# A change to a kernel

A Trainium2 kernel in Tile. Each change is traced through the code before it is run; then its result is given, and at the end why.

## The inputs

From the reference program:

~~~python
D_MODEL = 1024
BATCH = 1
SEQ = 512
DEPTH = 1
CHUNK = 64
Q_BLOCK = 128
EPS = 1e-6
N_BRANCHES = 4
BRANCH_WIDTH = D_MODEL // 4
HEADS = 4
HEAD_DIM = BRANCH_WIDTH // HEADS
D_FF = 4 * D_MODEL
DN_DK = HEAD_DIM
DN_DV = HEAD_DIM
CONV_K = 4
MLA_NOPE = HEAD_DIM
MLA_ROPE = HEAD_DIM // 2
MLA_V = HEAD_DIM
MLA_Q_LORA = D_MODEL // 4
MLA_KV_LORA = D_MODEL // 8
ROPE_THETA = 10000.0
GLA_DK = HEAD_DIM // 2
GLA_DV = HEAD_DIM
GLA_RANK = 16
GLA_TAU = 16.0
FOX_DH = HEAD_DIM
IN_SIZES = (
    HEADS * (2 * DN_DK + DN_DV), HEADS * DN_DV, HEADS, HEADS,
    MLA_Q_LORA, MLA_KV_LORA, MLA_ROPE,
    HEADS * GLA_DK, HEADS * GLA_DK, HEADS * GLA_DV, HEADS * GLA_DV, GLA_RANK,
    HEADS * FOX_DH, HEADS * FOX_DH, HEADS * FOX_DH, HEADS,
)
IN_WIDTH = sum(IN_SIZES)
kernel_name = 'hybrid_gated_parallel_mixer_block'
_drawn_inputs = setup_inputs
def setup_inputs(seed: int = 0) -> dict:
    key = jax.random.key(seed)
    ks = jax.random.split(key, 24)
    L, D, f32 = DEPTH, D_MODEL, jnp.float32
    def nrm(i, shape, scale):
        return jax.random.normal(ks[i], shape, f32) * scale
    def gain(i, shape):
        return 1.0 + 0.1 * jax.random.normal(ks[i], shape, f32)
    conv_width = HEADS * (2 * DN_DK + DN_DV)
    dt = jnp.exp(jax.random.uniform(ks[7], (L, HEADS), f32, math.log(1e-3), math.log(1e-1)))
    return {
        'x': nrm(0, (BATCH, SEQ, D), 1.0),
        'norm_mix_pre': gain(1, (L, D)),
        'norm_mix_post': gain(2, (L, D)),
        'norm_mlp_pre': gain(3, (L, D)),
        'norm_mlp_post': gain(4, (L, D)),
        'w_in': nrm(5, (L, D, IN_WIDTH), D ** -0.5),
        'dn_conv': nrm(8, (L, CONV_K, conv_width), CONV_K ** -0.5),
        'dn_a_log': jnp.log(jax.random.uniform(ks[6], (L, HEADS), f32, 1.0, 16.0)),
        'dn_dt_bias': dt + jnp.log(-jnp.expm1(-dt)),
        'dn_norm': gain(9, (L, DN_DV)),
        'mla_q_norm': gain(10, (L, MLA_Q_LORA)),
        'mla_w_q_up': nrm(11, (L, MLA_Q_LORA, HEADS * (MLA_NOPE + MLA_ROPE)), MLA_Q_LORA ** -0.5),
        'mla_kv_norm': gain(12, (L, MLA_KV_LORA)),
        'mla_w_kv_up': nrm(13, (L, MLA_KV_LORA, HEADS * (MLA_NOPE + MLA_V)), MLA_KV_LORA ** -0.5),
        'gla_w_gate_up': nrm(14, (L, GLA_RANK, HEADS * GLA_DK), GLA_RANK ** -0.5),
        'gla_gate_bias': nrm(15, (L, HEADS * GLA_DK), 0.1),
        'gla_norm': gain(16, (L, GLA_DV)),
        'fox_f_bias': jax.random.uniform(ks[17], (L, HEADS), f32, 1.0, 3.0),
        'w_branch_up': nrm(18, (L, N_BRANCHES, BRANCH_WIDTH, D), BRANCH_WIDTH ** -0.5),
        'w_gate': nrm(19, (L, N_BRANCHES, D, D), D ** -0.5),
        'b_gate': nrm(20, (L, N_BRANCHES, D), 0.1),
        'w_out': nrm(21, (L, D, D), D ** -0.5),
        'w_mlp_in': nrm(22, (L, D, D_FF), D ** -0.5),
        'w_mlp_out': nrm(23, (L, D_FF, D), D_FF ** -0.5),
    }
def setup_inputs(seed=0):
    import zlib
    import numpy as np
    out = dict(_drawn_inputs(seed))
    spreads = {}
    factors = {'mla_q_norm': 4.922,
     'mla_kv_norm': 3.642,
     'gla_gate_bias': 9.902,
     'dn_norm': 3.928,
     'gla_w_gate_up': 4.146,
     'gla_norm': 3.641,
     'fox_f_bias': 24.096}
    for name, (base, spread) in spreads.items():
        noise = np.random.default_rng([zlib.crc32(name.encode()), seed]).standard_normal(out[name].shape)
        drawn = base * np.exp(spread * noise) if base else spread * noise
        out[name] = jnp.asarray(drawn.astype(out[name].dtype))
    for name, factor in factors.items():
        out[name] = (out[name] * factor).astype(out[name].dtype)
    return out
~~~

## The kernel

This version passes the check below. Parts that the changes do not touch are left out, as marked.

~~~python
import math
from contextlib import ExitStack
import concourse.bass as bass
import concourse.tile as tile
from concourse import mybir
from concourse._compat import with_exitstack
F32 = mybir.dt.float32
F32R = mybir.dt.float32r
I32 = mybir.dt.int32
AF = mybir.ActivationFunctionType
ALU = mybir.AluOpType
AX = mybir.AxisListType
PSUM = bass.MemoryType.PSUM
P = 128
D = 1024
S = 512
KD = D // P
NT = S // P
H = 4
C = 64
NCH = S // C
DFF = 4 * D
EPS = 1e-6
NEG = -1.0e30
DN_Q, DN_Z, DN_B, DN_A = 0, 768, 1024, 1028
M_CQ, M_CKV, M_KPE = 1032, 1288, 1416
G_Q, G_K, G_V, G_G, G_LR = 1448, 1576, 1704, 1960, 2216
X_Q, X_K, X_V, X_F = 2232, 2488, 2744, 3000
_CO = {}
# ... lines 30 to 41 stand in the diff
    import numpy as np
    c = np.zeros((P, NCONST), np.float32)
    def put(name, a):
        o, w = _CO[name]
        c[:, o:o + w] = a
    i = np.arange(P)
    s, q = i[:, None], i[None, :]
    same = (s // C) == (q // C)
    put("ident", np.eye(P))
    put("maskA", np.where(same & (q > s), 0.0, NEG))
    put("maskQ", np.where(same & (q >= s), 0.0, NEG))
    put("maskF", np.where(q <= s, 0.0, NEG))
    put("maskM", np.where((q // C) <= (s // C), 0.0, NEG))
    put("off16", (s // 16) != (q // 16))
# ... lines 56 to 72 left out
    rowc = np.zeros((P, 4), np.float32)
    rowc[96:100, 0] = -1.0
    rowc[100:104, 0] = 1.0
    rowc[104:108, 0] = -1.0
    rowc[0:4, 1] = -math.log(8.0)
    rowc[:, 2] = EPS
    put("rowc", rowc)
    t = np.arange(S)
    dm = np.zeros((P, S), np.float32)
    dm[:] = (t % C != 0)[None, :]
    dm[96:100] = 1.0
    dm[104:108] = 0.0
    put("dmask", dm)
    inv = 1.0 / (np.float32(10000.0) ** (np.arange(0, 32, 2, dtype=np.float32) / np.float32(32)))
    ang = t.astype(np.float32)[None, :] * inv.astype(np.float32)[:, None]
# ... lines 88 to 113 stand in the diff
    pe, dve, act, pool, sp = nc.tensor, nc.vector, nc.scalar, nc.gpsimd, nc.sync
    dbg = dbg or {}
    def mark(name):
        if "marks" in dbg:
            dbg["marks"].append((int(nc.next_id()), name))
    def dump(name, ap):
        if name in dbg:
            sp.dma_start(out=dbg[name], in_=ap)
    const = ctx.enter_context(tc.tile_pool(name="const", bufs=1))
    wpool = ctx.enter_context(tc.tile_pool(name="wpool", bufs=1))
    big = ctx.enter_context(tc.tile_pool(name="big", bufs=1))
    small = ctx.enter_context(tc.tile_pool(name="small", bufs=1))
    psp = ctx.enter_context(tc.tile_pool(name="psp", bufs=1, space=PSUM))
    def ps_acc():
        return psp.tile([P, 512], F32, name="acc", tag="acc", bufs=3)
    def ps_sm():
        return psp.tile([P, 512], F32, name="sm", tag="sm", bufs=5)
    def big_tile(name, dt):
        return big.tile([P, KD, S], dt, name=name, tag="big", bufs=2)
    def tiny(name, cols=1):
        return small.tile([P, cols], F32, name=name, tag=f"tiny{cols}", bufs=8)
    def split(hi, lo, src, hi_src=None):
        act.copy(out=hi, in_=src)
# ... lines 137 to 143 stand in the diff
    xs = []
    for t in range(NT):
# ... lines 146 to 155 stand in the diff
    pool.dma_start(out=vrow[V_QN:V_QN + 2], in_=vr(I["mla_q_norm"][0]))
    pool.dma_start(out=vrow[V_KN:V_KN + 1], in_=I["mla_kv_norm"])
    pool.dma_start(out=vrow[V_GB:V_GB + 1], in_=I["gla_gate_bias"])
    for e in range(2):
        pool.dma_start(out=vrow[V_DN:V_DN + 1, C * e:C * e + C], in_=I["dn_norm"])
        pool.dma_start(out=vrow[V_GN:V_GN + 1, C * e:C * e + C], in_=I["gla_norm"])
    rowb = const.tile([P, 4], F32, name="rowb")
    pool.memset(rowb, 0.0)
    colv = lambda a: a.rearrange("l h -> h l")
# ... lines 165 to 182 stand in the diff
    vec = lambda r: vecs[:, r:r + 1]
    vecn = lambda r: vneg[:, r:r + 1]
    w_in = I["w_in"][0]
    def raw_tile():
        return wpool.tile([P, 1024], F32, name="raw", tag="raw", bufs=4)
    def raw_cols(w, c0):
        rv = raw_tile().rearrange("p (k c) -> p k c", k=KD)
        sp.dma_start(out=rv, in_=w.rearrange("(k p) c -> p k c", p=P)[:, :, c0:c0 + P])
        return rv
    def w_split(rv):
        hi = wpool.tile([P, 1024], F32R, name="whi", tag="whi", bufs=3)
        lo = wpool.tile([P, 1024], F32R, name="wlo", tag="wlo", bufs=3)
        shape = rv.shape
        n = 1
        for d in shape[1:]:
            n *= d
        if len(shape) == 3:
            hv = hi[:, 0:n].rearrange("p (k c) -> p k c", k=shape[1])
            lv = lo[:, 0:n].rearrange("p (k c) -> p k c", k=shape[1])
        else:
            hv, lv = hi[:, 0:n], lo[:, 0:n]
        split(hv, lv, rv)
        return hv, lv
    def stat_tiles(w, c0, ncol):
        for c in range(c0, c0 + ncol, P):
            yield w_split(raw_cols(w, c))
# ... lines 209 to 212 left out
    def proj(wt, rh, rl, sl=slice(0, S)):
        ps = ps_acc()
        hi, lo = wt
        for k in range(KD):
            mm3(ps[:, sl], hi[:, k], lo[:, k], rh[:, k, sl], rl[:, k, sl], k == 0, k == KD - 1)
        return ps
    hh = big_tile("hh", F32R)
    hl = big_tile("hl", F32R)
# ... lines 221 to 225 left out
    def transpose_norm(src, dh, dl, t, gain_row, scratch):
        ssq = tiny("ssq")
        hb = scratch.tile([P, D], F32, name="hb", tag="hb", bufs=3)
        act.activation(out=hb, in_=src, func=AF.Square, accum_out=ssq)
        r = rms_cols(ssq, D, "rstd")
        dve.tensor_scalar(out=hb, in0=src, scalar1=r, scalar2=None, op0=ALU.mult)
        for g in range(2):
            ps = ps_sm()
            for k in range(4):
                kk = g * 4 + k
                pe.transpose(out=ps[:, k * P:(k + 1) * P], in_=hb[:, kk * P:(kk + 1) * P], identity=ident)
            for k in range(4):
                kk = g * 4 + k
                ts = slice(t * P, (t + 1) * P)
                act.activation(out=dh[:, kk, ts], in_=ps[:, k * P:(k + 1) * P], func=AF.Copy, scale=vec(gain_row + kk))
# ... lines 241 to 274 stand in the diff
            rv = raw_tile().rearrange("p (k c) -> p k c", k=4)
            sp.dma_start(out=rv, in_=w_in.rearrange("(k p) c -> p k c", p=P)[:, 4 * a:4 * a + 4, c0:c0 + 256])
            ws.append(w_split(rv))
        for t in range(NT):
            ps = ps_acc()
            for k in range(KD):
                hi, lo = ws[k // 4]
                ts = slice(t * P, (t + 1) * P)
                mm3(ps[:, 0:256], hh[:, k, ts], hl[:, k, ts], hi[:, k % 4], lo[:, k % 4], k == 0, k == KD - 1)
            act.copy(out=vtok[g][:, t], in_=ps[:, 0:256])
    def silu(dst, src):
        sg = tmp("sg")
        act.activation(out=sg, in_=src, func=AF.Exp, scale=-1.0)
        act.activation(out=sg, in_=sg, func=AF.Ln, bias=1.0)
        act.activation(out=sg, in_=sg, func=AF.Exp, scale=-1.0)
        dve.tensor_tensor(out=dst, in0=src, in1=sg, op=ALU.mult)
    def softplus(dst, z, rows):
        e, l, m = tmp("sp_e")[rows], tmp("sp_l")[rows], tmp("sp_m")[rows]
        act.activation(out=e, in_=z, func=AF.Abs)
        act.activation(out=e, in_=e, func=AF.Exp, scale=-1.0)
        act.activation(out=l, in_=e, func=AF.Ln, bias=1.0)
        dve.tensor_scalar(out=m, in0=e, scalar1=-0.25, scalar2=1.0 / 3.0, op0=ALU.mult, op1=ALU.add)
        dve.tensor_tensor(out=m, in0=m, in1=e, op=ALU.mult)
        dve.scalar_tensor_tensor(out=m, in0=m, scalar=-0.5, in1=e, op0=ALU.add, op1=ALU.mult)
        dve.scalar_tensor_tensor(out=m, in0=m, scalar=1.0, in1=e, op0=ALU.add, op1=ALU.mult)
        dve.tensor_scalar(out=e, in0=e, scalar1=1.0 / 32.0, scalar2=None, op0=ALU.is_lt)
        dve.copy_predicated(out=l, mask=e.bitcast(I32), data=m)
        dve.scalar_tensor_tensor(out=dst, in0=z, scalar=0.0, in1=l, op0=ALU.max, op1=ALU.add)
    mark("dnproj")
# ... lines 304 to 318 stand in the diff
    wv = w_in.rearrange("(k p) c -> p k c", p=P)
    for dst, src, n in ((0, M_KPE, 32), (32, M_KPE + 16, 16), (48, M_KPE, 16), (64, G_LR, 16),
                        (96, X_F, 4), (100, DN_A, 4), (104, DN_B, 4)):
# ... lines 322 to 341 stand in the diff
                      in0=gch[:, :, C - 1:C].broadcast_to([32, NCH, C]), in1=gch, op=ALU.subtract)
    ps = ps_sm()
    for m in range(4):
        sq = tmp("sq")
        act.activation(out=sq, in_=qkvT[m], func=AF.Square)
        pe.matmul(out=ps[0:32], lhsT=cv("ind", 32 * m, 32 * m + 32), rhs=sq, start=m == 0, stop=m == 3)
    act.activation(out=RF[0:32], in_=ps[0:32], func=AF.Ln, bias=eps_col[0:32])
    dve.tensor_scalar(out=RF[0:32], in0=RF[0:32], scalar1=-0.5,
                      scalar2=cst[0:32, _CO["rowc"][0] + 1:_CO["rowc"][0] + 2], op0=ALU.mult, op1=ALU.add)
    act.copy(out=RS[0:32], in_=RF[0:32])
    dve.tensor_tensor(out=RS[32:64], in0=RF[0:32], in1=RS[0:32].bitcast(F32), op=ALU.subtract)
    act.copy(out=RS[R9], in_=RF[R9])
    dve.tensor_tensor(out=RS[64:96], in0=RF[R9], in1=RS[R9].bitcast(F32), op=ALU.subtract)
    dump("RF", RF)
    mark("cols")
    cols = br.tile([P, NT, 16], F32, name="cols")
    ps = ps_sm()
    for j in range(NT):
        pe.matmul(out=ps[:, 16 * j:16 * j + 16], lhsT=RF[:, j * P:(j + 1) * P], rhs=cv("selcol"),
                  start=j == 0, stop=j == NT - 1, skip_group_check=True)
    pv = ps[:, 0:16 * NT].rearrange("p (j c) -> p j c", c=16)
    dve.tensor_copy(out=cols[:, :, 0:4], in_=pv[:, :, 0:4])
    act.activation(out=cols[:, :, 4:16], in_=pv[:, :, 4:16], func=AF.Exp)
# ... lines 365 to 378 stand in the diff
            dve.scalar_tensor_tensor(out=w_[:, js], in0=ps[:, js], scalar=cols[:, j, h:h + 1], in1=cv(mask),
                                     op0=ALU.add, op1=ALU.add)
        act.activation(out=w_, in_=w_, func=AF.Exp)
        p, r = h // 2, slice(C * (h % 2), C * (h % 2) + C)
        ps2 = ps_sm()
        for j in range(NT):
            js = slice(j * P, (j + 1) * P)
            pe.matmul(out=ps2[:, js], lhsT=qkvT[2 + p][r, js], rhs=qkvT[rhs_i + p][r, js], start=j == 0,
                      stop=j == NT - 1, skip_group_check=True)
        dve.tensor_tensor(out=dst, in0=ps2, in1=w_, op=ALU.mult)
    dram = ctx.enter_context(tc.tile_pool(name="dram", bufs=1, space=bass.MemoryType.DRAM))
    d_a = dram.tile([8, 16, 16, 16], F32, name="d_a")
    d_x = dram.tile([2, 8, 16, 16, 16], F32, name="d_x")
    QK = []
    ATs = br.tile([P, H * NT, P], F32, name="ATs")
    XD = [br.tile([P, H * NT, P], F32, name=f"XD{z}") for z in range(2)]
    for z in range(2):
        pool.memset(XD[z], 0.0)
# ... lines 397 to 403 stand in the diff
    mark("inv16")
    zat = tmp("zat").rearrange("p (z s c) -> p z s c", z=2, s=16)
    za, zt = zat[:, 0], zat[:, 1]
    zx = tmp("zx").rearrange("p (z s c) -> p z s c", z=2, s=16)
    sp.dma_start(out=za, in_=d_a.rearrange("b g s c -> (b g) s c"))
    z0 = zx[:, 0]
    dve.memset(z0, 0.0)
    dve.memset(z0.rearrange("p s c -> p (s c)")[:, 0:256:17], 1.0)
    for c in range(15, 0, -1):
        w_ = 16 - c
        dve.tensor_tensor(out=zt[:, 0:c, 0:w_], in0=za[:, 0:c, c:c + 1].broadcast_to([P, c, w_]),
                          in1=z0[:, c:c + 1, c:16].broadcast_to([P, c, w_]), op=ALU.mult)
        dve.tensor_tensor(out=z0[:, 0:c, c:16], in0=z0[:, 0:c, c:16], in1=zt[:, 0:c, 0:w_], op=ALU.subtract)
    dve.tensor_copy(out=zx[:, 1], in_=z0.rearrange("p s c -> p c s"))
    sp.dma_start(out=d_x.rearrange("z b g s c -> (b g) z (s c)"), in_=zx.rearrange("p z s c -> p z (s c)"))
    for z in (1, 0):
        for b in range(8):
            bs = slice(16 * b, 16 * b + 16)
            sp.dma_start(out=XD[z][bs, :, bs], in_=d_x[z, b].rearrange("g s c -> s g c"))
# ... lines 423 to 436 stand in the diff
    kbg, vb = qkvT[2:4], qkvT[4:6]
    ktl = [slot("ktl", "ktl", 2) for _ in range(2)]
    for src, outs in ((kbg, ((kbg, 4), (ktl, 12))), (vb, ((vb, 8),))):
        for p in range(2):
            ps = ps_sm()
            for j in range(NT):
                pe.transpose(out=ps[:, j * P:(j + 1) * P], in_=src[p][:, j * P:(j + 1) * P], identity=ident)
            for lst, c0 in outs:
                dve.tensor_tensor(
                    out=lst[p].rearrange("p (j e c) -> p j e c", j=NT, e=2),
                    in0=ps.rearrange("p (j e c) -> p j e c", j=NT, e=2),
                    in1=cols[:, :, c0 + 2 * p:c0 + 2 * p + 2].unsqueeze(3).broadcast_to([P, NT, 2, C]),
                    op=ALU.mult)
    mark("horner")
    wT = []
    for h in range(H):
        x16, y = flat(XD[0], h), flat(XD[1], h)
        ps = ps_sm()
# ... lines 455 to 470 left out
        ps = ps_sm()
# ... lines 472 to 476 left out
        act.copy(out=vb[p].rearrange("p (j e c) -> p j e c", j=NT, e=2)[:, :, e],
                 in_=ps[:, 0:256].rearrange("p (j c) -> p j c", c=C))
        ps = ps_sm()
# ... lines 480 to 484 left out
        act.copy(out=wT[p][C * e:C * e + C], in_=ps[C * e:C * e + C])
    mark("recur")
    u = vb
    oT = qd
# ... lines 489 to 493 left out
    for n in range(NCH):
# ... lines 495 to 510 left out
        if n < NCH - 1:
# ... lines 512 to 515 left out
            for e in range(2):
                es = slice(C * e, C * e + C)
                for p in range(2):
                    dve.scalar_tensor_tensor(out=nxt[es, p, es], in0=cur[es, p, es], scalar=cd[es, p, n:n + 1],
                                             in1=psk[es, p * P + C * e:p * P + C * e + C], op0=ALU.mult, op1=ALU.add)
        if o == 1:
            js = slice(j * P, (j + 1) * P)
            for h in range(H):
                p, e = h // 2, h % 2
                pe.matmul(out=pso[C * e:C * e + C, p * P:(p + 1) * P], lhsT=u[p][:, j * P + C * e:j * P + C * e + C],
                          rhs=QK[h][:, js], start=False, stop=h == 3, skip_group_check=True)
            for p in range(2):
                act.copy(out=oT[p][:, js], in_=pso[:, p * P:(p + 1) * P])
# ... lines 529 to 537 stand in the diff
            act.activation(out=sq, in_=oT[p], func=AF.Square)
            ps = ps_sm()
            pe.matmul(out=ps, lhsT=cv("bd64"), rhs=sq, start=True, stop=True)
            act.activation(out=sq, in_=ps, func=AF.Ln, scale=1.0 / C, bias=eps_col)
            act.activation(out=sq, in_=sq, func=AF.Exp, scale=-0.5)
# ... lines 543 to 550 stand in the diff
            n = (j + 1) * P
            pts = []
            for e in range(2):
                ps = ps_sm()
                pe.matmul(out=ps[:, 0:n], lhsT=qT[e][0:rows, j * P:n], rhs=kT[e][0:rows, 0:n], start=True, stop=True)
                dve.tensor_tensor(out=ps[:, j * P:n], in0=ps[:, j * P:n], in1=mask, op=ALU.add)
                mx = tiny("mx")
                dve.tensor_reduce(out=mx, in_=ps[:, 0:n], axis=AX.X, op=ALU.max, negate=True)
                if scale != 1.0:
                    dve.tensor_scalar(out=mx, in0=mx, scalar1=scale, scalar2=None, op0=ALU.mult)
                pr = ap.tile([P, S], F32, name="prob", tag="prob", bufs=3)
                sm = tiny("rowsum")
                act.activation(out=pr[:, 0:n], in_=ps[:, 0:n], func=AF.Exp, bias=mx, scale=scale, accum_out=sm)
                dve.reciprocal(out=sm, in_=sm)
                dve.tensor_scalar(out=pr[:, 0:n], in0=pr[:, 0:n], scalar1=sm, scalar2=None, op0=ALU.mult)
                pst = ps_sm()
                for k in range(j + 1):
                    pe.transpose(out=pst[:, k * P:(k + 1) * P], in_=pr[:, k * P:(k + 1) * P], identity=ident)
                pt = ap.tile([P, S], F32, name="probT", tag="probT", bufs=4)
                act.copy(out=pt[:, 0:n], in_=pst[:, 0:n])
                pts.append(pt)
            psb = ps_sm()
            for e in range(2):
                for k in range(j + 1):
# ... lines 575 to 608 stand in the diff
    gB = gt_("gB")
    for n in range(NCH):
        cs = slice(C * n, C * n + C)
        dve.tensor_tensor_scan(out=gB[:, cs], data0=cv("ones", 0, C), data1=gz[:, cs], initial=0.0,
                               op0=ALU.mult, op1=ALU.add)
# ... lines 614 to 635 stand in the diff
        pe.transpose(out=ps[:, j * P:(j + 1) * P], in_=gt[:, j * P:(j + 1) * P], identity=ident)
    act.copy(out=ktg, in_=ps)
    at = []
    for h in range(H):
        hs = slice(32 * h, 32 * h + 32)
        a_ = gt_(f"gat{h}")
        pool.memset(a_, 0.0)
        ps = ps_sm()
        for j in range(NT):
            js = slice(j * P, (j + 1) * P)
            pe.matmul(out=ps[:, js], lhsT=k_in[hs, js], rhs=q_in[hs, js], start=j == 0, stop=j == NT - 1,
                      skip_group_check=True, tile_position=(32 * h, 0))
        dve.copy_predicated(out=a_.rearrange("p (j c) -> p j c", c=P),
                            mask=cv("inc").bitcast(I32).unsqueeze(1).broadcast_to([P, NT, P]),
# ... lines 650 to 653 left out
    for i in range(2):
        Sg.append(gp.tile([P, 256], F32, name=f"Sg{i}"))
    for n in range(NCH):
# ... lines 657 to 665 left out
        if n > 0:
            sm_ = gp.tile([P, 256], F32, name="Smask", tag="Smask", bufs=1)
            pool.tensor_tensor(out=sm_, in0=cur, in1=cv("bd32"), op=ALU.mult)
            for p in range(2):
                pe.matmul(out=pso[:, p * P + C * o:p * P + C * o + C], lhsT=sm_[:, p * P:(p + 1) * P],
                          rhs=q_in[:, C * n:C * n + C], start=False, stop=o == 1 and p == 1, skip_group_check=True)
        if n < NCH - 1:
            psk = ps_sm()
            pe.matmul(out=psk[:, 0:256], lhsT=ktg[rs, j * P:(j + 1) * P], rhs=vtok[0][rs, j], start=True, stop=True)
            if n == 0:
                dve.tensor_copy(out=nxt, in_=psk[:, 0:256])
            else:
                dve.scalar_tensor_tensor(out=nxt, in0=cur, scalar=cdg[:, n:n + 1], in1=psk[:, 0:256],
                                         op0=ALU.mult, op1=ALU.add)
# ... lines 680 to 696 stand in the diff
    for k in range(2):
        pool.tensor_copy(out=wq[:, k, 0:256].rearrange("p (h c) -> p h c", c=C), in_=wqv[:, k, :, 0:64])
        pool.tensor_copy(out=wq[:, k, 256:384].rearrange("p (h c) -> p h c", c=32), in_=wqv[:, k, :, 64:96])
        rot = wq[:, k, 384:512].rearrange("p (h c) -> p h c", c=32)
        pool.tensor_copy(out=rot[:, :, 0:16], in_=wqv[:, k, :, 80:96])
# ... lines 702 to 725 stand in the diff
        ps = ps_sm()
        for k in range(2):
            pe.matmul(out=ps, lhsT=wq[:, k, c0:c0 + P], rhs=cq[k], start=k == 0, stop=k == 1)
        return ps
    for p in range(2):
        ps = q_up(P * p)
        for e in range(2):
# ... lines 733 to 747 stand in the diff
        for e in range(2):
            act.copy(out=mk[2 * p + e][0:C], in_=ps[C * e:C * e + C])
    vm = mp_.tile([P, NT, 256], F32, name="vm")
    for t in range(NT):
        ps = ps_sm()
        pe.matmul(out=ps[:, 0:256], lhsT=ckv[:, t * P:(t + 1) * P], rhs=wkv[:, 1], start=True, stop=True)
        act.copy(out=vm[:, t], in_=ps[:, 0:256])
# ... lines 755 to 761 stand in the diff
    mpool = ctx.enter_context(tc.tile_pool(name="mpool", bufs=1, side="right"))
    def m_tile(name, dt):
        return mpool.tile([P, KD, S], dt, name=name, tag="mbig", bufs=2)
    mh = m_tile("mh", F32R)
    ml = m_tile("ml", F32R)
    upst = ExitStack()
    upool = upst.enter_context(tc.tile_pool(name="upool", bufs=1, side="right"))
    brh = [upool.tile([P, 2, S], F32R, name=f"brh{i}") for i in range(4)]
    brl = [upool.tile([P, 2, S], F32R, name=f"brl{i}") for i in range(4)]
    for i in range(4):
        for p in range(2):
            split(brh[i][:, p], brl[i][:, p], brT[i][:, p])
    for mp in range(KD):
        gts = {}
        for i in range(4):
# ... lines 777 to 783 stand in the diff
                gts[i, a] = g
        for a in range(1):
            m = mp
            rv = raw_tile().rearrange("p (k c) -> p k c", k=KD)
            sp.dma_start(out=rv, in_=I["w_branch_up"][0].rearrange("i (k p) c -> p (i k) c", p=P)[:, :, P * m:P * m + P])
            hi, lo = w_split(rv)
# ... lines 790 to 812 left out
    def rows_split(w, k, n):
        outs = []
# ... lines 815 to 820 left out
        ps = [[ps_acc() if 2 * t + c < 3 else ps_sm() for c in range(2)] for t in range(NT)]
# ... lines 822 to 861 left out
    for m, wt in enumerate(stat_tiles(I["w_mlp_in"][0], 0, DFF)):
# ... lines 863 to 865 left out
        ps = proj(wt, h2h, h2l)
        dst = u2[-1][:, m % 8]
# ... lines 868 to 878 left out
    def fin2(t, ps):
        post_norm(ps, gpost2, x1[:, t], x1[:, t])
        sp.dma_start(out=out[0, t * P:(t + 1) * P, :], in_=x1[:, t])
    rowproj(I["w_mlp_out"][0], DFF // P, u_split, fin2)
_INS = ['x', 'norm_mix_pre', 'norm_mix_post', 'norm_mlp_pre', 'norm_mlp_post', 'w_in', 'dn_conv', 'dn_a_log',
        'dn_dt_bias', 'dn_norm', 'mla_q_norm', 'mla_w_q_up', 'mla_kv_norm', 'mla_w_kv_up', 'gla_w_gate_up',
        'gla_gate_bias', 'gla_norm', 'fox_f_bias', 'w_branch_up', 'w_gate', 'b_gate', 'w_out', 'w_mlp_in', 'w_mlp_out']
_OUTS = [((1, 512, 1024), 'float32')]
def kernel(**inputs):
    import numpy as _np
    import concourse.bacc as _bacc
    import concourse.tile as _tile
    from concourse import mybir as _mybir
# ... lines 892 to 900 stand in the diff
    for i, (shape, dtype) in enumerate(_OUTS):
        dt = _mybir.dt.from_np(_np.dtype(dtype))
        outs.append(nc.dram_tensor(f"out_{i}_dram", shape, dt, kind="ExternalOutput").ap())
    with _tile.TileContext(nc) as tc:
        hybrid_mixer_kernel(tc, aps, outs[0])
    r = _run(nc, [arrays], core_ids=[0])
    got = tuple(r.results[0][f"out_{i}_dram"] for i in range(len(_OUTS)))
    return got[0]
~~~

## The check

Each version is built for the chip and then run in the instruction-level simulator with its race detector on. The run must end, and the outputs must be finite and agree with the reference within bounds. A version can fail by a data race, a semaphore race, a deadlock, NaN or inf, wrong values, a read of memory that it has not written, or a refusal by the build. The simulator fills memory that was never written with NaN and refuses most reads of bytes that still belong to an earlier tile. Tile gives a tile its slot at its first write; tiles of one tag take their slots in the order in which the code first writes them, while other ready work may be reordered; a deadlock over slots is found when the kernel is built.

## Change 1, to the kernel above

~~~diff
--- before.py
+++ after.py
@@ -30,12 +30,11 @@
 _n = 0
 for _name, _w in (("ident", 128), ("maskA", 128), ("maskQ", 128), ("maskF", 128), ("maskM", 128),
                   ("off16", 128), ("bd64", 128), ("ones", 128), ("inc", 128), ("bd32", 256), ("ind", 128),
-                  ("selcol", 16), ("rowc", 4), ("dmask", 512), ("cos", 512), ("sin", 512)):
+                  ("selcol", 16), ("selrow", 16), ("rowc", 4), ("dmask", 512), ("cos", 512), ("sin", 512)):
     _CO[_name] = (_n, _w)
     _n += _w
 NCONST = _n
-_SO = {"selA": 0, "selQ": 512, "selP": 1024, "selG": 1280}
-NSEL = 1536
+NKEEP = _CO["dmask"][0]
 V_CONV, V_PRE, V_MLP, V_BG, V_QN, V_KN, V_GB, V_DN, V_GN = 0, 24, 32, 40, 72, 74, 75, 76, 77
 NVEC = 78
 def constants():
@@ -88,26 +87,17 @@
     cs, sn = np.cos(ang), np.sin(ang)
     put("cos", np.tile(np.concatenate([cs, cs], 0), (4, 1)))
     put("sin", np.tile(np.concatenate([-sn, sn], 0), (4, 1)))
-    sel = np.zeros((P, NSEL), np.float32)
+    sel = np.zeros((P, 16), np.float32)
     for h in range(H):
-        a = slice(_SO["selA"] + P * h, _SO["selA"] + P * h + P)
-        b = slice(_SO["selQ"] + P * h, _SO["selQ"] + P * h + P)
         for base in (0, 32):
-            sel[base + 4 + h, a] = 1.0
-            sel[base + h, b] = 1.0
+            sel[base + 4 + h, h] = 1.0
+            sel[base + h, 4 + h] = 1.0
+            sel[base + h, 8 + h] = 1.0
         for base in (64, 96):
-            sel[base + 4 + h, a] = 1.0
-            sel[base + 8 + h, a] = 1.0
-            sel[base + 4 + h, b] = 1.0
-        p, e = h // 2, h % 2
-        a = slice(_SO["selP"] + P * p + C * e, _SO["selP"] + P * p + C * e + C)
-        b = slice(_SO["selG"] + P * p + C * e, _SO["selG"] + P * p + C * e + C)
-        for base in (0, 32):
-            sel[base + h, a] = 1.0
-        for base in (64, 96):
-            sel[base + 4 + h, a] = 1.0
-            sel[base + 4 + h, b] = 1.0
-    return c, sel
+            sel[base + 4 + h, [h, 4 + h, 8 + h, 12 + h]] = 1.0
+            sel[base + 8 + h, h] = 1.0
+    put("selrow", sel)
+    return c
 @with_exitstack
 def hybrid_mixer_kernel(ctx, tc, I, out, dbg=None):
     nc = tc.nc
@@ -137,7 +127,7 @@
         dve.tensor_tensor(out=lo, in0=src, in1=hi.bitcast(F32), op=ALU.subtract)
     act.preload_act_table_set("natural_log_exp_and_others")
     x_in = I["x"][0]
-    cst = const.tile([P, NCONST], F32, name="cst")
+    cst = const.tile([P, NKEEP], F32, name="cst")
     act.dma_start(out=cst[:, 0:128], in_=I["cst"][:, 0:128])
     pre = ExitStack()
     xpool = pre.enter_context(tc.tile_pool(name="xpool", bufs=1))
@@ -146,10 +136,12 @@
         x_t = xpool.tile([P, D], F32, name="x_t", tag="x_t", bufs=4)
         sp.dma_start(out=x_t, in_=x_in[t * P:(t + 1) * P, :])
         xs.append(x_t)
+    vpre = xpool.tile([P, P], F32, name="vpre")
     vrow = xpool.tile([P, P], F32, name="vrow")
+    pool.memset(vpre, 0.0)
     pool.memset(vrow, 0.0)
     vr = lambda a: a.rearrange("(r c) -> r c", c=P)
-    pool.dma_start(out=vrow[V_PRE:V_PRE + 8], in_=vr(I["norm_mix_pre"][0]))
+    act.dma_start(out=vpre[0:8], in_=vr(I["norm_mix_pre"][0]))
     pool.dma_start(out=vrow[V_CONV:V_CONV + 24], in_=I["dn_conv"][0].rearrange("j (m c) -> (j m) c", c=P))
     pool.dma_start(out=vrow[V_MLP:V_MLP + 8], in_=vr(I["norm_mlp_pre"][0]))
     pool.dma_start(out=vrow[V_BG:V_BG + 32], in_=I["b_gate"][0].rearrange("i (m c) -> (i m) c", c=P))
@@ -165,18 +157,24 @@
     pool.dma_start(out=rowb[96:100, 0:1], in_=colv(I["fox_f_bias"]), allow_slow_non_contiguous=True)
     pool.dma_start(out=rowb[100:104, 0:1], in_=colv(I["dn_dt_bias"]), allow_slow_non_contiguous=True)
     pool.dma_start(out=rowb[100:104, 1:2], in_=colv(I["dn_a_log"]), allow_slow_non_contiguous=True)
-    pool.dma_start(out=cst[:, 128:], in_=I["cst"][:, 128:])
+    pool.dma_start(out=cst[:, 128:], in_=I["cst"][:, 128:NKEEP])
     def cv(name, lo=0, hi=None):
         o, w = _CO[name]
         return cst[:, o + lo:o + (w if hi is None else hi)]
     ident = cv("ident")
     eps_col = cst[:, _CO["rowc"][0] + 2:_CO["rowc"][0] + 3]
     vecs = const.tile([P, P], F32, name="vecs")
+    pool.memset(vecs, 0.0)
     vneg = const.tile([P, P], F32, name="vneg")
+    def load_pre():
+        ps = ps_sm()
+        pe.transpose(out=ps[:, 0:P], in_=vpre, identity=ident)
+        dve.tensor_copy(out=vecs[:, V_PRE:V_PRE + 8], in_=ps[:, 0:8])
     def load_vecs():
         ps = ps_sm()
         pe.transpose(out=ps[:, 0:P], in_=vrow, identity=ident)
-        dve.tensor_copy(out=vecs, in_=ps[:, 0:P])
+        dve.tensor_copy(out=vecs[:, 0:V_PRE], in_=ps[:, 0:V_PRE])
+        dve.tensor_copy(out=vecs[:, V_MLP:], in_=ps[:, V_MLP:P])
         dve.tensor_scalar(out=vneg, in0=vecs, scalar1=-1.0, scalar2=None, op0=ALU.mult)
         act.activation(out=rowb[96:128, 2:3], in_=rowb[96:128, 1:2], func=AF.Exp)
         dve.tensor_scalar(out=rowb[96:128, 2:3], in0=rowb[96:128, 2:3], scalar1=-1.0, scalar2=None, op0=ALU.mult)
@@ -241,34 +239,37 @@
                 dve.scalar_tensor_tensor(out=dl[:, kk, ts], in0=ps[:, k * P:(k + 1) * P], scalar=vec(gain_row + kk),
                                          in1=dh[:, kk, ts].bitcast(F32), op0=ALU.mult, op1=ALU.subtract)
     mark("xnorm")
-    load_vecs()
+    load_pre()
     for t in range(NT):
         transpose_norm(xs[t], hh, hl, t, V_PRE, xpool)
+    load_vecs()
     dump("hh", hh.bitcast(F32))
     pre.close()
     ph1 = ExitStack()
     keep = ph1.enter_context(tc.tile_pool(name="keep", bufs=1))
     def tmp(name):
         return keep.tile([P, S], F32, name=name, tag="tmp", bufs=4)
+    prj = ExitStack()
+    prp = prj.enter_context(tc.tile_pool(name="prp", bufs=1))
+    def kslot(name, tag=None, bufs=1, dt=F32):
+        return prp.tile([P, S], dt, name=name, tag=tag or name, bufs=bufs)
     brT = [keep.tile([P, 2, S], F32, name=f"brT{i}") for i in range(4)]
-    pelr = keep.tile([P, S], F32, name="pelr")
-    kpe_r, lrT = pelr[0:32], pelr
-    fox = ExitStack()
-    fp = fox.enter_context(tc.tile_pool(name="fox", bufs=1, side="right"))
+    pelr = kslot("pelr")
     scr = ExitStack()
     br = scr.enter_context(tc.tile_pool(name="br", bufs=1))
     def slot(name, tag, bufs, dt=F32):
         return br.tile([P, S], dt, name=name, tag=tag, bufs=bufs)
-    sel = [slot("sel", "rows", 5, F32R) for _ in range(3)]
-    for i in range(3):
-        selraw = tmp("selraw")
-        pool.dma_start(out=selraw, in_=I["sel"][:, S * i:S * i + S])
-        act.copy(out=sel[i], in_=selraw)
-    def sl_sel(name, i):
-        o = _SO[name] + P * i
-        return sel[o // S][:, o % S:o % S + P]
+    def selector(kind, i):
+        o = _CO["selrow"][0] + 4 * kind
+        w = br.tile([P, P], F32R, name="selt", tag="selt", bufs=2)
+        if kind < 2:
+            act.copy(out=w, in_=cst[:, o + i:o + i + 1].broadcast_to([P, P]))
+        else:
+            act.copy(out=w.rearrange("p (e c) -> p e c", e=2),
+                     in_=cst[:, o + 2 * i:o + 2 * i + 2].unsqueeze(2).broadcast_to([P, 2, C]))
+        return w
     mark("vtok")
-    vtok = [keep.tile([P, NT, 256], F32, name="gv"), fp.tile([P, NT, 256], F32, name="xv")]
+    vtok = [prp.tile([P, NT, 256], F32, name=n) for n in ("gv", "xv")]
     for g, c0 in enumerate((G_V, X_V)):
         ws = []
         for a in range(2):
@@ -304,15 +305,14 @@
     qkvT = []
     for m, wt in enumerate(stat_tiles(w_in, DN_Q, 768)):
         ps = proj(wt, hh, hl)
-        y = tmp("conv")
+        y = slot("qkvT", "qkvT", 6)
         dve.tensor_scalar(out=y, in0=ps, scalar1=vec(V_CONV + 18 + m), scalar2=None, op0=ALU.mult)
         for j in range(3):
             sh = 3 - j
             dve.scalar_tensor_tensor(out=y[:, sh:], in0=ps[:, 0:S - sh], scalar=vec(V_CONV + 6 * j + m),
                                      in1=y[:, sh:], op0=ALU.mult, op1=ALU.add)
-        o = slot("qkvT", "qkvT", 6)
-        silu(o, y)
-        qkvT.append(o)
+        silu(y, y)
+        qkvT.append(y)
     mark("misc")
     mraw = raw_tile().rearrange("p (k c) -> p k c", k=KD)
     pool.memset(mraw, 0.0)
@@ -322,20 +322,18 @@
         pool.dma_start(out=mraw[:, :, dst:dst + n], in_=wv[:, :, src:src + n])
     misc = proj(w_split(mraw), hh, hl)
     mark("rows")
-    RF = slot("RF", "rows", 5)
-    RS = slot("RS", "rows", 5, F32R)
+    RF = slot("RF", "rows", 2)
+    RS = slot("RS", "rows", 2, F32R)
     R9 = slice(96, 128)
-    zrow = tmp("zrow")[R9]
+    zrow = slot("zrow", "wT", 2)[R9]
     dve.tensor_scalar(out=zrow, in0=misc[R9], scalar1=rowb[R9, 0:1],
                       scalar2=cst[R9, _CO["rowc"][0]:_CO["rowc"][0] + 1], op0=ALU.add, op1=ALU.mult)
-    kpe_t = tmp("kpe_t")[0:32]
-    dve.tensor_tensor(out=kpe_r, in0=misc[0:32], in1=cv("cos")[0:32], op=ALU.mult)
-    dve.tensor_tensor(out=kpe_t, in0=misc[32:64], in1=cv("sin")[32:64], op=ALU.mult)
-    dve.tensor_tensor(out=kpe_r, in0=kpe_r, in1=kpe_t, op=ALU.add)
-    act.copy(out=lrT[64:96], in_=misc[64:96])
+    act.copy(out=pelr[0:96], in_=misc[0:96])
+    dmask = slot("dmask", "wT", 2)
+    pool.dma_start(out=dmask, in_=I["cst"][:, _CO["dmask"][0]:_CO["dmask"][0] + S])
     softplus(zrow, zrow, R9)
     dve.tensor_scalar(out=zrow, in0=zrow, scalar1=rowb[R9, 2:3], scalar2=None, op0=ALU.mult)
-    dve.tensor_tensor_scan(out=RF[R9], data0=cv("dmask")[R9], data1=zrow, initial=0.0, op0=ALU.mult, op1=ALU.add)
+    dve.tensor_tensor_scan(out=RF[R9], data0=dmask[R9], data1=zrow, initial=0.0, op0=ALU.mult, op1=ALU.add)
     dve.memset(RF[64:96], 0.0)
     gch = RF[R9].rearrange("p (n c) -> p n c", c=C)
     dve.tensor_tensor(out=RF[32:64].rearrange("p (n c) -> p n c", c=C),
@@ -365,14 +363,14 @@
     cd = br.tile([P, 2, NCH], F32, name="cd")
     ps = ps_sm()
     for p in range(2):
-        pe.matmul(out=ps[:, NCH * p:NCH * p + NCH], lhsT=sl_sel("selG", p),
+        pe.matmul(out=ps[:, NCH * p:NCH * p + NCH], lhsT=selector(3, p),
                   rhs=RS.rearrange("r (n c) -> r n c", c=C)[:, :, C - 1], start=p == 0, stop=p == 1,
                   skip_group_check=True)
     act.activation(out=cd.rearrange("p a n -> p (a n)"), in_=ps[:, 0:2 * NCH], func=AF.Exp)
     mark("decayA")
-    def decay_mat(selname, h, mask, rhs_i, dst):
-        ps = ps_sm()
-        pe.matmul(out=ps, lhsT=sl_sel(selname, h), rhs=RS, start=True, stop=True)
+    def decay_mat(kind, h, mask, rhs_i, dst):
+        ps = ps_sm()
+        pe.matmul(out=ps, lhsT=selector(kind, h), rhs=RS, start=True, stop=True)
         w_ = tmp("dec")
         for j in range(NT):
             js = slice(j * P, (j + 1) * P)
@@ -397,7 +395,7 @@
     flat = lambda a, h: a[:, NT * h:NT * h + NT].rearrange("p j c -> p (j c)")
     AT = [flat(ATs, h) for h in range(H)]
     for h in range(H):
-        decay_mat("selA", h, "maskA", 2, AT[h])
+        decay_mat(0, h, "maskA", 2, AT[h])
     for b in range(8):
         bs = slice(16 * b, 16 * b + 16)
         sp.dma_start(out=d_a[b].rearrange("g s c -> s g c"), in_=ATs[bs, :, bs])
@@ -423,14 +421,14 @@
     mark("decayQ")
     for h in range(H):
         QK.append(slot("QK", "QK", 4))
-        decay_mat("selQ", h, "maskQ", 0, QK[h])
+        decay_mat(1, h, "maskQ", 0, QK[h])
         av = AT[h].rearrange("p (j c) -> p j c", c=P)
         pool.tensor_tensor(out=av, in0=av, in1=cv("off16").unsqueeze(1).broadcast_to([P, NT, P]), op=ALU.mult)
     mark("qd/tok")
     qd = qkvT[0:2]
     for p in range(2):
         ps = ps_sm()
-        pe.matmul(out=ps, lhsT=sl_sel("selP", p), rhs=RS, start=True, stop=True)
+        pe.matmul(out=ps, lhsT=selector(2, p), rhs=RS, start=True, stop=True)
         e_ = tmp("dec")
         act.activation(out=e_, in_=ps, func=AF.Exp)
         dve.tensor_tensor(out=qd[p], in0=qkvT[p], in1=e_, op=ALU.mult)
@@ -529,9 +527,9 @@
     def gate_proj(bi, zc0):
         for p, wt in enumerate(stat_tiles(w_in, zc0, 256)):
             psz = proj(wt, hh, hl)
-            z = tmp("zb")
+            z = brT[bi][:, p]
             act.copy(out=z, in_=psz)
-            silu(brT[bi][:, p], z)
+            silu(z, z)
     def head_norm(bi, gain_row, oT):
         for p in range(2):
             sq = tmp("sq")
@@ -543,8 +541,37 @@
             dve.scalar_tensor_tensor(out=sq, in0=oT[p], scalar=vec(gain_row), in1=sq, op0=ALU.mult, op1=ALU.mult)
             dve.tensor_tensor(out=brT[bi][:, p], in0=brT[bi][:, p], in1=sq, op=ALU.mult)
     mark("dnnorm")
+    head_norm(0, V_DN, oT)
+    mark("proj")
     gate_proj(0, DN_Z)
-    head_norm(0, V_DN, oT)
+    negf = tmp("negf")
+    dve.tensor_scalar(out=negf[R9], in0=RF[R9], scalar1=-1.0, scalar2=None, op0=ALU.mult)
+    fq = [kslot(f"fq{h}") for h in range(H)]
+    fk = [kslot(f"fk{h}") for h in range(H)]
+    for h in range(H):
+        pool.memset(fq[h][64:96], 1.0)
+        pool.memset(fk[h][64:96], 1.0)
+        pool.dma_start(out=fq[h][64:65], in_=RF[96 + h:97 + h])
+        pool.dma_start(out=fk[h][65:66], in_=negf[96 + h:97 + h])
+    scr.close()
+    for p in range(2):
+        for c0, dst, sc in ((X_Q, fq, 0.125), (X_K, fk, 1.0)):
+            ps = proj(w_split(raw_cols(w_in, c0 + P * p)), hh, hl)
+            for e in range(2):
+                act.activation(out=dst[2 * p + e][0:C], in_=ps[C * e:C * e + C], func=AF.Copy, scale=sc)
+    gqk = []
+    for wt in stat_tiles(w_in, G_Q, 256):
+        ps = proj(wt, hh, hl)
+        gqk.append(kslot("gqk", "gqk", 2))
+        act.copy(out=gqk[-1], in_=ps)
+    lat = []
+    for wt in stat_tiles(w_in, M_CQ, 384):
+        ps = proj(wt, hh, hl)
+        lat.append(kslot("lat", "lat", 3))
+        act.copy(out=lat[-1], in_=ps)
+    gate_proj(2, G_G)
+    ph1b = ExitStack()
+    fp = ph1b.enter_context(tc.tile_pool(name="ph1b", bufs=1))
     mark("fox")
     def attention(ap, p, qT, kT, rows, scale, mask, vt, bi):
         for j in range(NT):
@@ -575,34 +602,17 @@
                     pe.matmul(out=psb[C * e:C * e + C, 0:P], lhsT=vt(k, 2 * p + e), rhs=pts[e][:, k * P:(k + 1) * P],
                               start=k == 0, stop=k == j)
             act.copy(out=brT[bi][:, p, j * P:n], in_=psb[:, 0:P])
-    negf = tmp("negf")
-    dve.tensor_scalar(out=negf[R9], in0=RF[R9], scalar1=-1.0, scalar2=None, op0=ALU.mult)
     for p in range(2):
-        fq = [fp.tile([P, S], F32, name="aq", tag="aq", bufs=2) for _ in range(2)]
-        fk = [fp.tile([P, S], F32, name="ak", tag="ak", bufs=2) for _ in range(2)]
-        for e in range(2):
-            h = 2 * p + e
-            pool.memset(fq[e][64:96], 1.0)
-            pool.memset(fk[e][64:96], 1.0)
-            sp.dma_start(out=fq[e][64:65], in_=RF[96 + h:97 + h])
-            sp.dma_start(out=fk[e][65:66], in_=negf[96 + h:97 + h])
-        for c0, dst, sc in ((X_Q, fq, 0.125), (X_K, fk, 1.0)):
-            ps = proj(w_split(raw_cols(w_in, c0 + P * p)), hh, hl)
-            for e in range(2):
-                act.activation(out=dst[e][0:C], in_=ps[C * e:C * e + C], func=AF.Copy, scale=sc)
-        attention(fp, p, fq, fk, 66, 1.0, cv("maskF"), lambda k, h: vtok[1][:, k, C * h:C * h + C], 3)
-    fox.close()
-    scr.close()
+        attention(fp, p, fq[2 * p:2 * p + 2], fk[2 * p:2 * p + 2], 66, 1.0, cv("maskF"), lambda k, h: vtok[1][:, k, C * h:C * h + C], 3)
     mark("gla")
-    gla = ExitStack()
-    gp = gla.enter_context(tc.tile_pool(name="gla", bufs=1, side="right"))
+    gp = fp
     def gt_(name):
         return gp.tile([P, S], F32, name=name)
     gup = gp.tile([P, P], F32, name="gup")
     pool.memset(gup[64:96], 0.0)
     act.dma_start(out=gup[64:80], in_=I["gla_w_gate_up"][0])
     ps = ps_sm()
-    pe.matmul(out=ps, lhsT=gup[64:96], rhs=lrT[64:96], start=True, stop=True)
+    pe.matmul(out=ps, lhsT=gup[64:96], rhs=pelr[64:96], start=True, stop=True)
     gz = gt_("gz")
     dve.tensor_scalar(out=gz, in0=ps, scalar1=vec(V_GB), scalar2=-1.0, op0=ALU.add, op1=ALU.mult)
     softplus(gz, gz, slice(0, P))
@@ -614,22 +624,18 @@
     gBv = gB.rearrange("p (n c) -> p n c", c=C)
     cdg = gp.tile([P, NCH], F32, name="cdg")
     act.activation(out=cdg, in_=gBv[:, :, C - 1], func=AF.Exp, scale=-1.0 / 16)
-    (gq_w, gk_w) = list(stat_tiles(w_in, G_Q, 256))
-    ps = proj(gq_w, hh, hl)
     gi = tmp("gi")
     act.activation(out=gi, in_=gB, func=AF.Exp, scale=-1.0 / 16)
-    q_in = gt_("q_in")
-    dve.scalar_tensor_tensor(out=q_in, in0=ps, scalar=32.0 ** -0.5, in1=gi, op0=ALU.mult, op1=ALU.mult)
-    ps = proj(gk_w, hh, hl)
-    ge = tmp("gi")
-    act.activation(out=ge, in_=gB, func=AF.Exp, scale=1.0 / 16)
-    k_in = gt_("k_in")
-    dve.tensor_tensor(out=k_in, in0=ps, in1=ge, op=ALU.mult)
+    q_in, k_in = gqk
+    dve.scalar_tensor_tensor(out=q_in, in0=q_in, scalar=32.0 ** -0.5, in1=gi, op0=ALU.mult, op1=ALU.mult)
     gt = gz
     dve.tensor_tensor(out=gt.rearrange("p (n c) -> p n c", c=C), in0=gBv,
                       in1=gBv[:, :, C - 1:C].broadcast_to([P, NCH, C]), op=ALU.subtract)
     act.activation(out=gt, in_=gt, func=AF.Exp, scale=1.0 / 16)
-    dve.tensor_tensor(out=gt, in0=ps, in1=gt, op=ALU.mult)
+    dve.tensor_tensor(out=gt, in0=k_in, in1=gt, op=ALU.mult)
+    ge = tmp("gi")
+    act.activation(out=ge, in_=gB, func=AF.Exp, scale=1.0 / 16)
+    dve.tensor_tensor(out=k_in, in0=k_in, in1=ge, op=ALU.mult)
     ktg = gB
     ps = ps_sm()
     for j in range(NT):
@@ -680,17 +686,21 @@
         if o == 1:
             for p in range(2):
                 act.copy(out=oG[p][:, j * P:(j + 1) * P], in_=pso[:, p * P:(p + 1) * P])
-    gate_proj(2, G_G)
     head_norm(2, V_GN, oG)
-    gla.close()
     mark("mla")
-    mla = ExitStack()
-    mp_ = mla.enter_context(tc.tile_pool(name="mla", bufs=1))
+    mp_ = fp
     def mt_(name, tag=None, bufs=1):
         return mp_.tile([P, S], F32, name=name, tag=tag or name, bufs=bufs)
-    wqr = mp_.tile([P, 2, 384], F32, name="wqr")
+    cs_raw = raw_tile()
+    pool.dma_start(out=cs_raw, in_=I["cst"][:, _CO["cos"][0]:_CO["cos"][0] + 2 * S])
+    cs_sn = [cs_raw[:, 0:S], cs_raw[:, S:2 * S]]
+    kpe_r, kpe_t = pelr[0:32], tmp("kpe_t")[0:32]
+    dve.tensor_tensor(out=kpe_r, in0=pelr[0:32], in1=cs_sn[0][0:32], op=ALU.mult)
+    dve.tensor_tensor(out=kpe_t, in0=pelr[32:64], in1=cs_sn[1][32:64], op=ALU.mult)
+    dve.tensor_tensor(out=kpe_r, in0=kpe_r, in1=kpe_t, op=ALU.add)
+    wqr = raw_tile()[:, 0:768].rearrange("p (k c) -> p k c", k=2)
     act.dma_start(out=wqr, in_=I["mla_w_q_up"][0].rearrange("(k p) c -> p k c", p=P))
-    wkvr = mt_("wkvr")
+    wkvr = raw_tile()[:, 0:512]
     act.dma_start(out=wkvr, in_=I["mla_w_kv_up"][0])
     wq = mp_.tile([P, 2, 512], F32, name="wq")
     wqv = wqr.rearrange("p k (h c) -> p k h c", c=96)
@@ -702,24 +712,20 @@
         pool.tensor_copy(out=rot[:, :, 16:32], in_=wqv[:, k, :, 64:80])
     wkv = mp_.tile([P, 2, 256], F32, name="wkv")
     pool.tensor_copy(out=wkv.rearrange("p t (h c) -> p t h c", c=C), in_=wkvr.rearrange("p (h t c) -> p t h c", t=2, c=C))
-    def latent(c0, n, gain_row):
-        outs = []
+    def latent(outs, gain_row):
+        n = len(outs)
         ps2 = ps_sm()
-        for m, wt in enumerate(stat_tiles(w_in, c0, n * P)):
-            ps = proj(wt, hh, hl)
-            c_ = mt_("lat", "lat", 3)
-            act.copy(out=c_, in_=ps)
+        for m in range(n):
             sq = tmp("sq")
-            act.activation(out=sq, in_=c_, func=AF.Square)
+            act.activation(out=sq, in_=outs[m], func=AF.Square)
             pe.matmul(out=ps2, lhsT=cv("ones"), rhs=sq, start=m == 0, stop=m == n - 1)
-            outs.append(c_)
         rs_ = tmp("dec")
         act.activation(out=rs_, in_=ps2, func=AF.Ln, scale=1.0 / (n * P), bias=eps_col)
         act.activation(out=rs_, in_=rs_, func=AF.Exp, scale=-0.5)
         for m in range(n):
             dve.scalar_tensor_tensor(out=outs[m], in0=outs[m], scalar=vec(gain_row + m), in1=rs_, op0=ALU.mult, op1=ALU.mult)
         return outs
-    cq = latent(M_CQ, 2, V_QN)
+    cq = latent(lat[0:2], V_QN)
     mq = [mt_(f"mq{h}") for h in range(H)]
     mk = [mt_(f"mk{h}") for h in range(H)]
     def q_up(c0):
@@ -733,15 +739,15 @@
             act.copy(out=mq[2 * p + e][0:C], in_=ps[C * e:C * e + C])
     pe_c = tmp("dec")
     ps = q_up(256)
-    dve.tensor_tensor(out=pe_c, in0=ps, in1=cv("cos"), op=ALU.mult)
+    dve.tensor_tensor(out=pe_c, in0=ps, in1=cs_sn[0], op=ALU.mult)
     pe_s = tmp("dec")
     ps = q_up(384)
-    dve.tensor_tensor(out=pe_s, in0=ps, in1=cv("sin"), op=ALU.mult)
+    dve.tensor_tensor(out=pe_s, in0=ps, in1=cs_sn[1], op=ALU.mult)
     for h in range(H):
         hs = slice(32 * h, 32 * h + 32)
         dve.tensor_tensor(out=mq[h][64:96], in0=pe_c[hs], in1=pe_s[hs], op=ALU.add)
         act.copy(out=mk[h][64:96], in_=kpe_r)
-    ckv = latent(M_CKV, 1, V_KN)[0]
+    ckv = latent(lat[2:3], V_KN)[0]
     for p in range(2):
         ps = ps_sm()
         pe.matmul(out=ps, lhsT=wkv[:, 0, P * p:P * p + P], rhs=ckv, start=True, stop=True)
@@ -755,7 +761,8 @@
     for p in range(2):
         attention(mp_, p, mq[2 * p:2 * p + 2], mk[2 * p:2 * p + 2], 96, 96.0 ** -0.5, cv("maskM"),
                   lambda k, h: vm[:, k, C * h:C * h + C], 1)
-    mla.close()
+    ph1b.close()
+    prj.close()
     for i in range(4):
         dump(f"brh{i}", brT[i])
     mark("merge")
@@ -777,7 +784,7 @@
             for a in range(1):
                 m = mp
                 ps = proj(w_split(raw_cols(I["w_gate"][0, i], P * m)), hh, hl)
-                g = upool.tile([P, S], F32, name="gate", tag="gate", bufs=9)
+                g = (keep if mp == 0 else upool).tile([P, S], F32, name="gate", tag="gate", bufs=4 if mp == 0 else 8)
                 act.activation(out=g, in_=ps, func=AF.Exp, scale=-1.0, bias=vecn(V_BG + 8 * i + m))
                 act.activation(out=g, in_=g, func=AF.Ln, bias=1.0)
                 act.activation(out=g, in_=g, func=AF.Exp, scale=-1.0)
@@ -892,9 +899,9 @@
     from concourse.bass_utils import run_bass_kernel_spmd as _run
     nc = _bacc.Bacc("TRN2", target_bir_lowering=False, num_devices=1)
     arrays, aps = {}, {}
-    cst, sel = constants()
-    for name in _INS + ["cst", "sel"]:
-        a = cst if name == "cst" else sel if name == "sel" else _np.ascontiguousarray(inputs[name])
+    cst = constants()
+    for name in _INS + ["cst"]:
+        a = cst if name == "cst" else _np.ascontiguousarray(inputs[name])
         arrays[f"in_{name}_dram"] = a
         aps[name] = nc.dram_tensor(f"in_{name}_dram", a.shape, _mybir.dt.from_np(a.dtype), kind="ExternalInput").ap()
     outs = []
~~~

### Trace

1. Hunks in order.
- Constants: a 16-column `selrow` replaces the 1536-column `sel`, and `NKEEP` marks where `dmask` starts.
- `cst` is cut to `NKEEP`.
- `vpre` is added, with `load_pre` before the norms and `load_vecs` after them.
- Pool `prp` is added and holds `pelr`, `gv` and `xv`. `selector` builds `selt` tiles (2 slots).
- The convolution writes its `qkvT` slot directly.
- `rows` falls to 2 slots. `zrow` and `dmask` use tag `wT`. `pelr` takes raw `misc`.
- `decay_mat` and the two other selector users call `selector`.
- `gate_proj` works in place in `brT`, and the calls at `dnnorm` are reordered.
- The fox, GLA and MLA projections are hoisted before `ph1b`.
- GLA uses `gqk`. MLA uses `lat` and raw tiles for cos, sin and weights.
- Pool closes change, and the merge gates come from `keep` or `upool`.
- The host inputs lose `sel`.

2. Do the selector columns equal the old blocks? Kind 0, head h: rows 4+h, 36+h, 68+h, 72+h, 100+h and 104+h are one, as in old `selA`. Kind 1 has rows h, 32+h, 68+h, 100+h, matching `selQ`. Kind 2 has the same rows in column 8+h. For p=1 the slice starts at o+2 and gives heads 2 and 3, each spread over 64 columns. Kind 3 has rows 68+h and 100+h only, matching `selG`. Each ACT copy reads SBUF with step 0 and writes a full F32R tile before its matmul. With two `selt` slots, each is released by its own matmul, so nothing cycles.

3. Constants width: 9·128 + 256 + 128 + 16 + 16 + 4 = 1572 = `NKEEP`. The DMA has destination `cst[:, 128:]` and source `128:NKEEP`, both 1444 wide. `rowc` lies at 1568 to 1571, inside. The printed uses of `dmask`, `cos` and `sin` through `cv` are all replaced.

4. Vectors: `pool.memset(vecs, 0.0)` covers everything. `load_pre` transposes a zero-filled `vpre`, whose rows 0 to 7 come by DMA, and writes columns 24 to 31. `transpose_norm` reads `vec(24+kk)`, kk 0 to 7, which are those columns. `load_vecs` then fills 0 to 23 and 32 to 127, before `pre.close()`. `vneg` reads a fully written tile.

5. Convolution: m=0, 3 and 5 each take one of six `qkvT` slots. The first write `y = ps*...` covers all 512 columns, and the later taps accumulate on `y[:, sh:]`. `silu(y, y)` reads the source last, in the multiply that writes it, element for element. The result is the same as before.

6. Rows: `zrow` is first written by the tensor_scalar on partitions 96:128. `softplus` needs three `tmp` tiles out of four. `dmask` arrives by DMA with 512 columns before the scan, and both scan inputs start at partition 96. `pelr[0:96]` is written from `misc[0:96]`. The rows without weights are zeros from the `mraw` memset. Allocation of the later `wT` tiles is in left-out lines; the last printed reader of `zrow` and `dmask` is the scan, which waits for neither.

7. The `dnnorm` calls. Old order: `gate_proj(0, DN_Z)` then `head_norm(0, V_DN, oT)`. New order: `head_norm(0, V_DN, oT)`, then `mark("proj")`, then `gate_proj(0, DN_Z)`. What does `head_norm` need? For p=0 it forms `sq` from `oT[0]` through Square, the `bd64` matmul, Ln and Exp, then the gain multiply. It ends with `dve.tensor_tensor(out=brT[bi][:, p], in0=brT[bi][:, p], in1=sq, op=ALU.mult)`. With bi=0 that is a read of `brT[0][:, 0]`, 512 columns on 128 partitions.

8. Who wrote those bytes as `brT[0]`? The tile is created by `brT = [keep.tile(...)]`, with no memset. The printed writers of `brT[i]` are `gate_proj` (bi 0 and 2), `head_norm`, and the `attention` copy (bi 3 and 1). The first `gate_proj(0, ...)` is now later in program order. `attention` with bi=3 writes another tile, later still. Lines 489-493, 495-510 and 512-515 of the recurrence are left out, but the old code filled `brT[0]` completely by `silu`, so nothing printed suggests a writer there. The tensor_tensor is therefore both first reader and first writer: the slot is given at that instruction, and its input is read before anything of this tile exists.

9. What lies in the slot? `keep` opens after `pre.close()` and so may take bytes that `xpool` held (`x_t`, `vpre`, `vrow`, `hb`). They are either an earlier tile's bytes or untouched NaN fill. Could dependency tracking move `gate_proj` ahead? No: its write comes after the read in program order, so the write-after-read edge holds it back. The same happens for p=1. Had the read been tolerated, `gate_proj` would then overwrite `brT[0]` with silu(z) alone, dropping the delta-net branch; values would be wrong anyway.

10. Contrast: `gate_proj(2, G_G)` comes before `head_norm(2, V_GN, oG)`, so branch 2 is in the right order. Fox and MLA write `brT[3]` and `brT[1]` by copy only.

11. Hoisted fox operands: rows 64:96 of `fq` and `fk` are set to 1, then DMA puts `RF` in row 64 and `negf` in row 65. Rows 0:64 come from the projection, and 66 rows are read. `scr.close()` follows the DMAs that read `RF`. All covered.

12. GLA: `gt` multiplies the raw `k_in` before `k_in` is scaled by `ge`; order kept. The matmul reads `gup[64:96]` and `pelr[64:96]`, both at partition 64.

13. MLA: `cs_raw` takes 1024 columns, cos then sin. Three of the four raw slots are live (`cs_raw`, `wqr`, `wkvr`), and none of their readers needs a further raw tile. The `pelr[32:64]` and sin `[32:64]` inputs share a quadrant. `lat` holds three tiles in three slots, read at 0:2 and 2:3.

14. Closes run `scr`, then `ph1b`, then `prj`, inner first. Space: constants shrink by about 6 KiB and the right-side fox pool goes, while `prp` adds about 36 KiB and the `keep` gates may add 8. The full total needs left-out tiles and cannot be formed. Slots for `gate` with mp=0: four gates in four `keep` slots.

15. Weighing: the order fault of steps 7 to 9 holds on every schedule, since data dependencies fix it. It would surface in simulation as a read of unwritten or foreign bytes, ahead of NaN spread or wrong outputs. A build refusal over space remains a small possibility. The forecast is a failure at the DVE multiply in `head_norm(0, ...)`.

Verdict before the run: it reads memory that it has not written, or goes out of bounds (chance of passing: 3 in 100).

### Result

The version read memory that it had not written, or went out of bounds.

~~~text
RuntimeError: Attempt to read data for sbuf tensor brT0_259 (id: 30) accessed memory that's potentially conflicting with
  - x_t_76 (line 136, id: 7)
~~~

## Trying a fix

Steps 7 to 9 hold: brT0_259 (id 30) is `brT[0]`, first touched by the multiply in `head_norm(0, V_DN, oT)`; x_t_76 (line 136, id 7) is the earlier `xpool` owner of its bytes. The repair must put the complete write by `gate_proj(0, DN_Z)` first.

~~~diff
--- before.py
+++ after.py
@@ -542,7 +542,7 @@
             dve.tensor_tensor(out=brT[bi][:, p], in0=brT[bi][:, p], in1=sq, op=ALU.mult)
     mark("dnnorm")
+    gate_proj(0, DN_Z)
     head_norm(0, V_DN, oT)
     mark("proj")
-    gate_proj(0, DN_Z)
     negf = tmp("negf")
     dve.tensor_scalar(out=negf[R9], in0=RF[R9], scalar1=-1.0, scalar2=None, op0=ALU.mult)
~~~

`gate_proj(0, DN_Z)` writes both halves of `brT[0]` before `head_norm` multiplies them, so neither foreign bytes nor a dropped branch remains. No tile or slot is added, and the failing version already passed the build. The calls for branch 2 have this order already. The remaining risk is a second fault hidden behind the first, in the hoisted projections, the MLA raw tiles or the merge gates; the printed lines show none. Chance of passing: 92 in 100.

The patched version passed the check.

The run confirms that the order of the two calls was the fault and shows no second one; the patched version was not run on a chip. The patch cures the fault, since the multiply now takes silu(z). It gives up the change's placing of `head_norm` first and of this gate projection after `mark("proj")`; the other hoisted projections stay.

## Why change 1 failed

The deciding rule is that the simulator refuses most reads of a tile's bytes that have not yet been written as that tile, even when the read is an in-place operand. The order of calls comes from the code, and the refusal comes from the message.

Before the change, `gate_proj(0, DN_Z)` ran first and protected the multiply by filling `brT[0]` through `silu`.

A chip would be harmed too (not run): the multiply would use leftover bytes, and the later overwrite would lose the delta-net branch.

The trace in hindsight. The forecast was right. Steps 7 and 8 decided it, and step 9 foresaw both the bytes of `x_t` and the later overwrite. The counts hold: 1152 + 256 + 128 + 16 + 16 + 4 = 1572, 1572 - 128 = 1444, and `prp` is 2 + 8 + 16 + 4 + 6 = 36 KiB. Step 8 rested partly on the left-out recurrence lines, which the message settles, since `brT0` was still foreign. Step 6 left the later `wT` tiles open and step 14 left the space total open. The patched version keeps both parts unchanged, so neither fails the check.

To carry over. When a change reorders calls to helpers that update a shared tile in place, list for each tile the call that first fills it, and check that it still precedes every call that reads the tile, as any operand.
